# A change to a kernel

A Trainium2 kernel in raw Bass. Each change is traced through the code before it is run; then its result is given, and at the end why.

## The inputs

From the reference program:

~~~python
D_MODEL = 1024
BATCH = 1
SEQ = 512
DEPTH = 1
N_MEM = 256
EPS = 1e-6
GLA_HEADS = 4
GLA_DK = D_MODEL // (2 * GLA_HEADS)
GLA_DV = D_MODEL // GLA_HEADS
GLA_RANK = 16
GLA_GATE_NORM = 16.0
GLA_CHUNK = 64
DSA_HEADS = 8
DSA_KV_HEADS = 2
DSA_HD = D_MODEL // DSA_HEADS
IDX_HEADS = 8
IDX_DIM = 64
TOPK_MAX = 256
Q_BLOCK = 128
REL_BUCKETS = 32
REL_MAX_DIST = 128
X_HEADS = 4
X_HD = D_MODEL // X_HEADS
N_BRANCH = 3
SPLIT_SIZES = (
    GLA_HEADS * GLA_DK,
    GLA_HEADS * GLA_DK,
    GLA_HEADS * GLA_DV,
    GLA_RANK,
    GLA_HEADS * GLA_DV,
    DSA_HEADS * DSA_HD,
    DSA_KV_HEADS * DSA_HD,
    DSA_KV_HEADS * DSA_HD,
    IDX_HEADS * IDX_DIM,
    IDX_DIM,
    IDX_HEADS,
    DSA_HEADS * DSA_HD,
    X_HEADS * X_HD,
    X_HEADS * X_HD,
    N_BRANCH * D_MODEL,
)
W_IN_COLS = 11352
DEPTH_2 = 2
N_A_LAYERS = DEPTH_2 // 2
N_B_LAYERS = DEPTH_2 - N_A_LAYERS
HEAD_DIM = 64
ROPE_THETA = 10000.0
MLSTM_HEADS = 4
MLSTM_DQK = MLSTM_DV // 2
MLSTM_CHUNK = 64
def setup_inputs(seed=0):
    out = dict(first_inputs(seed))
    for name, value in second_inputs(seed + 1).items():
        if name != "x":
            out[name + "_2"] = value
    return out
def setup_inputs(seed=0):
    import zlib
    import numpy as np
    out = dict(_drawn_inputs(seed))
    spreads = {}
    factors = {'g_mem': 5.444,
     'g_mem_2': 3.64,
     'sinks_b_2': 27.334,
     'b_gla_a': 3.147,
     'g_gla': 2.872,
     'g_mlstm_out_2': 3.06,
     'g_kv_2': 8.0}
    for name, (base, spread) in spreads.items():
        noise = np.random.default_rng([zlib.crc32(name.encode()), seed]).standard_normal(out[name].shape)
        drawn = base * np.exp(spread * noise) if base else spread * noise
        out[name] = __import__('jax').numpy.asarray(drawn.astype(out[name].dtype))
    for name, factor in factors.items():
        out[name] = (out[name] * factor).astype(out[name].dtype)
    return out
~~~

## The kernel

This version passes the check below. Parts that the changes do not touch are left out, as marked.

~~~python
import math
from contextlib import ExitStack
import numpy as np
import concourse.bass as bass
from concourse import mybir
F32 = mybir.dt.float32
F32R = mybir.dt.float32r
I32 = mybir.dt.int32
U32 = mybir.dt.uint32
ALU = mybir.AluOpType
ACT = mybir.ActivationFunctionType
AX = mybir.AxisListType
P = 128
D = 1024
T = 512
NT = T // P
KT = D // P
C = 256
M = 256
# ... lines 20 to 26 left out
ML_H, ML_DK, ML_DV = 4, 96, 192
SOFTCAP = 15.0
SW_H, SW_KV, SW_HD = 12, 4, 64
MEM_H, MEM_HD = 4, 64
# ... lines 31 to 41 left out
V_PRE, V_MEM, V_GLA, V_MIX0, V_FFN0, V_KV, V_MIX1, V_FFN1, V_MEM0, V_MEM1 = (
# ... lines 43 to 57 left out
def slots():
    out = []
    def full(w, col, r0=0, rt=KT, n=C):
        out.append([(w, r0, rt, col, n, 0)])
    def run(w, col, n, **k):
        for c in range(0, n, C):
            full(w, col + c, **k)
# ... lines 65 to 84 left out
    for c in range(4):
        full("w_in", O_GATES + 2 * D + C * c)
        full("w_x_out", C * c)
# ... lines 88 to 98 stand in the diff
            for c in range(3):
                out.append([("w_in_b", 0, KT, 64 * SWA_ORDER[4 * c + i], 64, 64 * i) for i in range(4)])
            full("w_in_b", 768)
# ... lines 102 to 112 left out
class Waits:
    def __init__(self, eng, chain):
        self.eng, self.chain, self.at, self.links = eng, chain, {}, 0
    def next(self, sem, by=1):
        self.at[sem.name] = self.at.get(sem.name, 0) + by
        self.eng.wait_ge(sem, self.at[sem.name])
    def link(self, instruction):
        self.links += 1
        instruction.then_inc(self.chain, 1)
        self.eng.wait_ge(self.chain, self.links)
def build(nc, stream, x_in, mem_in, mem2_in, consts, cols, gposts, wup, gmlb, pos_in, line, out):
    ctx = ExitStack()
    with ctx:
# ... lines 126 to 129 left out
            def place(tensor, at, shape, dt=F32):
                with ExitStack() as inner:
                    if at:
                        inner.enter_context(nc.sbuf_tensor(f"before_{tensor}", [P, int(at * 256)], F32))
                    return inner.enter_context(nc.sbuf_tensor(tensor, shape, dt))
# ... lines 135 to 140 left out
        K = sb("K", [P, K_ALL])
        V = sb("V", [P, V_COLS])
        gpost = sb("gpost", [P, D])
        small = sb("small", [P, 512])
        place, close = region("H", 32)
# ... lines 146 to 152 stand in the diff
        close()
        place, close = region("XR", 16)
        X = place("X", 0, [P, NT, D])
# ... lines 156 to 159 left out
        place, close = region("R", 99)
        yhi = place("yhi", 0, [P, KT, T], F32R)
        ylo = place("ylo", 16, [P, KT, T], F32R)
        merged = place("merged", 32, [P, KT, T])
# ... lines 164 to 170 stand in the diff
        ztmp = place("ztmp", 48, [P, 2, T])
        gsig = place("gsig", 52, [P, 2, T])
# ... lines 173 to 199 left out
        mk = place("mk", 64, [P, 8, M])
        mv = place("mv", 72, [P, 2, D])
        xo = place("xo", 80, [P, 8, T])
# ... lines 203 to 210 stand in the diff
        mv2 = place("mv2", 79, [P, 2, M])
        lq = place("lq", 32, [P, ML_H, T])
        lk = place("lk", 40, [P, ML_H, T])
        lv = place("lv", 48, [P, NT, ML_H, ML_DV + 1])
        lo = place("lo", 61, [P, NT, 768])
        mq = place("mq", 73, [P, 2, T])
# ... lines 217 to 235 stand in the diff
        slg = place("slg", 89, [P, 2, NT, C])
        spt = place("spt", 81, [P, 7, P])
        cs = place("cs", 97, [P, 2, NT, 32])
# ... lines 239 to 243 left out
        PS = ctx.enter_context(nc.psum_tensor("PS", [P, 8, 512], F32))
        def col(tensor, a, n=1):
            return tensor[:, a:a + n]
        ident = K[:, K_ID:K_ID + P]
        u64 = K[:, K_U64:K_U64 + P]
        u128 = K[:, K_U128:K_U128 + P]
# ... lines 250 to 252 left out
        lcm = K[:, K_LCM:K_LCM + P]
# ... lines 254 to 256 left out
        epsc = K[:, K_EPS:K_EPS + 1]
        ss = small[:, 0:16]
        root = small[:, 16:32]
# ... lines 260 to 266 left out
        lgt = small[:, 136:168].rearrange("p (t g) -> p t g", t=NT)
        lex = small[:, 184:200].rearrange("p (t h) -> p t h", t=NT)
        lgf = small[:, 200:216].rearrange("p (t h) -> p t h", t=NT)
        bi = small[:, 216:280].rearrange("p (s j h) -> p s j h", s=4, j=4)
        rstd16 = small[:, 280:296]
# ... lines 272 to 274 left out
        posf = small[:, 312:316]
        posi = small[:, 316:320].bitcast(I32)
        lden = small[:, 320:324]
# ... lines 278 to 286 stand in the diff
            return S[name]
        raw_ready = [sem(f"raw_ready{p}") for p in range(2)]
# ... lines 289 to 291 left out
        pair_free = [sem(f"pair_free{p}") for p in range(2)]
# ... lines 293 to 309 left out
        def _(pe):
# ... lines 311 to 321 left out
            def gemm_features(hi, lo, groups=(0, P), tokens=T, arrival=None):
                nonlocal n, m
                slot_begin()
                p = n % 2
                for g, c in enumerate(groups):
                    for k in range(KT):
                        if arrival and g == 0:
                            arrival(k)
                        last = three(PS[:, 2 * (m % 2) + g, 0:tokens], k, KT,
                                     (whi[:, p, k, c:c + P], wlo[:, p, k, c:c + P]), (hi[:, k, :], lo[:, k, :]))
                last.then_inc(slot_used[p], 1)
                n, m = n + 1, m + 1
            def gemm_tokens(hi, lo, width=C, tiles=NT, arrival=None):
                nonlocal n, m
                slot_begin()
                p = n % 2
                for t in range(tiles):
                    out_ = PS[:, 2 * (m % 2) + t // 2, (t % 2) * C:(t % 2) * C + width]
                    for k in range(KT):
                        if arrival and t == 0:
                            arrival(k)
                        last = three(out_, k, KT, (hi[:, k, t * P:t * P + P], lo[:, k, t * P:t * P + P]),
                                     (whi[:, p, k, 0:width], wlo[:, p, k, 0:width]))
                last.then_inc(slot_used[p], 1)
                n, m = n + 1, m + 1
# ... lines 347 to 352 stand in the diff
                for t in range(tiles):
                    w.next(ready)
                    for k in range(KT):
                        last = nc.tensor.matmul(PS[:, k, t * P:t * P + P], src[:, t, k * P:k * P + P], diagonals[:, t, :],
                                                start=True, stop=True)
                        if t == tiles - 1:
                            last.then_inc(S["norm_turned"], 1)
                w.next(S["hlo_ready"], 4)
            def normed(k):
# ... lines 362 to 588 left out
                        n += 1
                w.next(S["ffo_free"], 2)
# ... lines 591 to 636 stand in the diff
                    w.next(S["y_lo"])
                for t in range(NT):
                    if k == 0:
                        w.next(S["hm_done"])
                    last = nc.tensor.transpose(PS[:, 4 + k % 4, t * P:t * P + P],
                                               hm[:, t].rearrange("p h d -> p (h d)")[:, k * P:k * P + P], ident)
# ... lines 643 to 672 stand in the diff
                for t in range(NT):
# ... lines 674 to 699 left out
        def _(act):
            w = Waits(act, S["act_chain"])
            n = m = 0
            def copy(out_, in_, scale=1.0, func=ACT.Copy):
                return nc.scalar.activation(out_, in_, func, scale=scale)
# ... lines 705 to 710 left out
            def pair():
                return PS[:, 2 * (m % 2):2 * (m % 2) + 2, :]
            def pair_tokens():
                return pair().rearrange("p b (u c) -> p (b u) c", u=2)
            def taken(instruction):
                nonlocal n, m
                instruction.then_inc(pair_free[m % 2], 1)
                split(n + 2)
                n, m = n + 1, m + 1
            def computed():
                act.wait_ge(slot_used[n % 2], n // 2 + 1)
            def store_features(dst, c, scale=1.0, tokens=T):
                computed()
                taken(copy(dst[:, 2 * c:2 * c + 2, :], pair()[:, :, 0:tokens], scale))
            def store_tokens(dst, c, scale=1.0, tiles=NT, func=ACT.Copy):
                computed()
                taken(copy(dst[:, :, c * C:(c + 1) * C], pair_tokens()[:, 0:tiles, :], scale, func))
            def passed():
                nonlocal n, m
                split(n + 2)
                n, m = n + 1, m + 1
            def row_roots(src, junk, tiles, out_, arrival, signal):
                for t in range(tiles):
                    arrival(t)
                    w.link(nc.scalar.activation(junk[:, t], src[:, t], ACT.Square, accum_out=ss[:, out_ + t:out_ + t + 1]))
                    nc.scalar.activation(root[:, out_ + t:out_ + t + 1], ss[:, out_ + t:out_ + t + 1], ACT.Sqrt, bias=epsc,
                                         scale=1.0 / D).then_inc(S[signal], 1)
            def new_roots(o):
                row_roots(X, o, NT, 4, lambda t: w.next(S["x_new"]), "norm_root")
            def memory_roots(src, junk, loads):
                row_roots(src, junk, 2, 8, lambda t: act.wait_ge(S["mem_loaded"], 16 * loads), "mem_root")
            def upper(gain, hi, ks=range(KT)):
                for k in ks:
                    w.next(S["norm_turned"])
                    copy(hi[:, k, :], PS[:, k, 0:hi.shape[2]], V[:, gain + k:gain + k + 1]).then_inc(S["hhi_ready"], 1)
# ... lines 746 to 756 left out
            def mixed(junk):
                for c in range(4):
                    computed()
# ... lines 760 to 768 stand in the diff
            def z_products(o):
# ... lines 770 to 773 left out
            def output_upper(o, c):
                w.next(S["z_prod"])
                copy(yhi[:, 2 * c:2 * c + 2, :], o[:, 2 * c:2 * c + 2, :]).then_inc(S["y_hi"], 1)
            def merge(last=False):
                for c in range(4):
                    computed()
                    if c:
                        act.wait_ge(pair_free[(m + 1) % 2], (m + 1) // 2)
                    taken(copy(gsig[:, :, :], pair(), func=ACT.Sigmoid))
                    passed()
                    if last:
                        w.next(S["merged_ready"])
                        copy(dhi[:, 2 * c:2 * c + 2, :], merged[:, 2 * c:2 * c + 2, :]).then_inc(S["y_hi"], 1)
# ... lines 787 to 798 left out
            def memory_attention(heads, cross, dst):
                p_, pt_ = (xp, xpt) if cross else (xp2, xpt2)
                def exps(h):
                    for t in range(NT):
                        last = nc.scalar.activation(p_[:, h % 2, t, :],
                                                    PS[:, 2 * (h % 2) + t // 2, (t % 2) * C:(t % 2) * C + C], ACT.Exp,
                                                    bias=nmax[:, h % 2, t:t + 1], accum_out=psum_[:, h % 2, t:t + 1])
# ... lines 806 to 877 left out
            def exps(u):
                L = (u // 4 + 1) * P
                for i in range(2):
                    last = nc.scalar.activation(lg[:, u % 2, i, 0:L], lg[:, u % 2, i, 0:L], ACT.Exp,
                                                bias=nmax[:, u % 2, i:i + 1], accum_out=psum_[:, u % 2, i:i + 1])
# ... lines 883 to 886 left out
            def output(u):
                qt, heads = u // 4, 2 * (u % 4)
# ... lines 889 to 904 left out
            def feed_forward(gain):
# ... lines 906 to 912 left out
                with act.Fori(0, FFT // 2) as i:
                    act.wait_ge(slot_used[sg], i + (kg + 1))
                    copy(fs[:, :, :], PS[:, 2 * pg:2 * pg + 2, :], func=ACT.Silu).then_inc(pair_free[pg], 1)
# ... lines 916 to 931 left out
                o_roots()
# ... lines 933 to 982 stand in the diff
            for ks in (range(4), range(4, KT)):
                split_before = w.at[S["norm_turned"].name] + ks[0]
                upper(V_KV, hhi, ks)
                for i, k in enumerate(ks):
# ... lines 987 to 1006 stand in the diff
                                         accum_out=psum_[:, h % 2, t:t + 1])
                return nc.scalar.activation(esink[:, h % 2, :], nmax[:, h % 2, :], ACT.Exp, bias=V[:, V_SINK + h:V_SINK + h + 1])
# ... lines 1009 to 1019 left out
        def _(dve):
# ... lines 1021 to 1027 left out
            def pair():
                return PS[:, 2 * (m % 2):2 * (m % 2) + 2, :]
            def passed(count=1):
                nonlocal n, m
                for _ in range(count):
                    split(n + 2)
                    n, m = n + 1, m + 1
            def stored():
                for b in range(2):
                    dve.wait_ge(pair_free[b], (m + 1 - b) // 2)
# ... lines 1038 to 1041 left out
            def memory_diagonals():
                for t in range(2):
                    diagonal(t, mdiag, 8, S["mem_root"], S["mdiag_ready"])
            def lower(gain, hi, lo, ks=range(KT)):
                for k in ks:
                    w.next(S["hhi_ready"])
                    V_.scalar_tensor_tensor(lo[:, k, :], PS[:, k, 0:hi.shape[2]], V[:, gain + k:gain + k + 1],
                                            hi[:, k, :], ALU.mult, ALU.subtract).then_inc(S["hlo_ready"], 1)
            def take_output(o, c, banks, free):
                w.next(S["o_sq"])
                if c == 3:
                    V_.tensor_reduce(ss[:, 0:NT], part[:, :, :], AX.X, ALU.add).then_inc(S["o_sum"], 1)
                V_.tensor_tensor(o[:, :, c * C:(c + 1) * C], banks,
                                 gpost[:, c * C:(c + 1) * C].unsqueeze(1).broadcast_to([P, NT, C]), ALU.mult).then_inc(free, 1)
# ... lines 1056 to 1061 left out
            def residual(o, more=True):
                w.next(S["o_root"])
                w.link(V_.reciprocal(rstd[:, 0:NT], root[:, 0:NT]))
                for t in range(NT):
                    V_.scalar_tensor_tensor(X[:, t], o[:, t], rstd[:, t:t + 1], X[:, t], ALU.mult, ALU.add).then_inc(S["x_new"], 1)
                    if more and t:
# ... lines 1068 to 1078 stand in the diff
                    .then_inc(S["y_lo"], 1)
            def z_products(o):
                for c in range(4):
                    oc = o[:, 2 * c:2 * c + 2, :]
                    dve.wait_ge(pair_free[m % 2], m // 2 + 1)
                    V_.tensor_tensor(oc, oc, ztmp[:, :, :], ALU.mult).then_inc(S["z_prod"], 1)
                    passed()
                    output_lower(o, c)
            def merge(branch):
                nonlocal n, m
                for c in range(4):
                    mc = merged[:, 2 * c:2 * c + 2, :]
                    dve.wait_ge(pair_free[m % 2], m // 2 + 1)
                    passed()
                    dve.wait_ge(slot_used[n % 2], n // 2 + 1)
                    if branch == 0:
                        last = V_.tensor_tensor(mc, pair(), gsig[:, :, :], ALU.mult)
                        last.then_inc(pair_free[m % 2], 1)
# ... lines 1097 to 1111 left out
            def attention(units, p, count, peaks, sink=False):
                def scale(u):
# ... lines 1114 to 1257 left out
            def feed_forward(gain, loads, more=True):
# ... lines 1259 to 1264 left out
                with dve.Fori(0, FFT // 2) as i:
# ... lines 1266 to 1271 left out
                    V_.tensor_copy(small[:, 336:337], fa[:, 0, 0:1]).then_inc(S["ffn_a"], 1)
# ... lines 1273 to 1276 left out
                    V_.tensor_tensor(wlo[:, su], raw[:, su], whi[:, su], ALU.subtract).then_inc(lo_ready[su], 1)
# ... lines 1278 to 1288 left out
            dve.wait_ge(S["x_again"], 16)
            residual(o_mix)
# ... lines 1291 to 1299 stand in the diff
            w.next(S["gate_abs"])
# ... lines 1301 to 1350 stand in the diff
            for ks in (range(4), range(4, KT)):
# ... lines 1352 to 1362 stand in the diff
                                    inv.unsqueeze(1).broadcast_to([P, NT, 32]), ALU.mult))
            for j in range(2):
# ... lines 1365 to 1368 left out
                w.link(V_.scalar_tensor_tensor(arg, kf, -TURN[2], arg, ALU.mult, ALU.add))
                if j == 0:
# ... lines 1371 to 1395 stand in the diff
                V_.tensor_tensor(slg[:, b, 0, P:C], ps_[:, 0, P:C], swa[:, P:C], ALU.add)
                w.link(V_.tensor_tensor(slg[:, b, 1:NT], ps_[:, 1:NT, :], swa.unsqueeze(1).broadcast_to([P, NT - 1, C]), ALU.add))
# ... lines 1398 to 1407 left out
        def _(pool):
            w = Waits(pool, S["pool_chain"])
            def gain(i):
                if i:
                    pool.wait_ge(S["x_new"], NT * i)
                pool.dma_start(gpost[:, :], gposts[i:i + 1, :].broadcast_to([P, D])).then_inc(S["gpost_loaded"], 16)
            gain(0)
            w.next(S["line_ready"])
            pool.dma_start(bass.AP(line.tensor, 0, [[LINE_HEAD, DSA_H], [LINE + 1, P], [1, 384]]),
                           linet[:, :].unsqueeze(1).broadcast_to([DSA_H, P, 384])).then_inc(S["line_stored"], 16)
# ... lines 1418 to 1427 left out
            pool.dma_start(memx[:, :, :], mem_in.rearrange("(t p) d -> p t d", p=P)).then_inc(S["mem_loaded"], 16)
            gain(1)
            pool.dma_start(memxa[:, :, :], mem2_in.rearrange("(t p) d -> p t d", p=P)).then_inc(S["mem_loaded"], 16)
            pool.dma_start(gmb[:, :], gmlb.broadcast_to([P, 768])).then_inc(S["gml_loaded"], 16)
            gain(2)
            gain(3)
            pool.dma_start(memx[:, :, :], mem2_in.rearrange("(t p) d -> p t d", p=P)).then_inc(S["mem_loaded"], 16)
            gain(4)
        @block.sync
        def _(sp):
            for t in range(NT):
                sp.dma_start(X[:, t, :], x_in[t * P:t * P + P, :]).then_inc(S[f"x_loaded{t}"], 16)
# ... lines 1440 to 1489 left out
        for name, row, tiles, column, width, place in pieces:
# ... lines 1491 to 1493 left out
    for at, v in ((V_PRE, a["g_pre"][0]), (V_MEM, a["g_mem"][0]), (V_GLA, a["g_gla"][0]),
                  (V_MIX0, a["g_mix_pre_2"][0]), (V_FFN0, a["g_ffn_pre_2"][0]), (V_KV, a["g_kv_2"]),
                  (V_MIX1, a["g_mix_pre_2"][1]), (V_FFN1, a["g_ffn_pre_2"][1]),
                  (V_MEM0, a["g_mem_2"][0]), (V_MEM1, a["g_mem_2"][1])):
# ... lines 1498 to 1521 left out
~~~

## The check

Each version is built for the chip and then run in the instruction-level simulator with its race detector on. The run must end, and the outputs must be finite and agree with the reference within bounds. A version can fail by a data race, a semaphore race, a deadlock, NaN or inf, wrong values, a read of memory that it has not written, or a refusal by the build. The simulator fills memory that was never written with NaN and refuses most reads of bytes that still belong to an earlier tile. The race detector takes semaphore waits and drains, with what follows from them, as order. Queue order serves between TensorE's matmuls and transposes, except in the row-tile case below; on another engine it does not order a compute instruction's write after an earlier compute instruction's read, whatever the distance. It also counts as data races, when nothing orders them, two engines on one PSUM bank and 32-partition quadrant, reads included; two matmuls from different row tiles of one tiling mode into one bank and quadrant; and two Pool instructions in which different Q7 cores both read or both write the same 16 partitions, the cores being counted from each operand's start partition. A wait on an engine's compute instruction covers its earlier compute instructions. Most reads of SBUF or PSUM bytes last written under another tensor's name are refused, padding included.

## Change 1, to the kernel above

~~~diff
--- before.py
+++ after.py
@@ -88,11 +88,12 @@
     run("w_o", 0, 1024)
     for layer in range(2):
         if layer == 0:
-            for c in range(8):
+            full("w_in_a", 2304, n=8)
+            for c in range(4):
                 full("w_in_a", 192 * c, n=192)
-            run("w_in_a", 1536, 768)
-            full("w_in_a", 2304, n=8)
-            full("w_in_a", 2312)
+            for h in range(ML_H):
+                full("w_in_a", 192 * (4 + h), n=192)
+                full("w_in_a", 1536 + C * h if h < 3 else 2312)
         else:
             full("w_kv", 0)
             full("w_kv", 256)
@@ -146,7 +147,6 @@
         hhi = place("hhi", 0, [P, KT, T], F32R)
         hlo = place("hlo", 16, [P, KT, T], F32R)
         o_ffn = place("o_ffn", 0, [P, NT, D])
-        hm = place("hm", 0, [P, NT, ML_H, ML_DV])
         xp2 = place("xp2", 16, [P, 2, NT, M])
         xpt2 = place("xpt2", 24, [P, 2, T])
         mo = place("mo", 28, [P, 2, T])
@@ -164,7 +164,7 @@
         dhi = place("dhi", 64, [P, KT, T], F32R)
         dlo = place("dlo", 80, [P, KT, T], F32R)
         diag = place("diag", 88, [P, NT, P])
-        mdiag = place("mdiag", 90, [P, 2, P])
+        mdiag = place("mdiag", 96, [P, 2, P])
         junk1 = place("junk1", 0, [P, NT, C])
         junk2 = place("junk2", 92, [P, NT, C])
         o_mix = place("o_mix", 48, [P, NT, D])
@@ -203,8 +203,8 @@
         memx = place("memx", 64, [P, 2, D])
         memxa = place("memxa", 0, [P, 2, D])
         memj = place("memj", 72, [P, 2, D])
-        mhi = place("mhi", 8, [P, KT, M], F32R)
-        mlo = place("mlo", 16, [P, KT, M], F32R)
+        mhi = place("mhi", 0, [P, KT, M], F32R)
+        mlo = place("mlo", 8, [P, KT, M], F32R)
         xp = place("xp", 0, [P, 2, NT, M])
         xpt = place("xpt", 8, [P, 2, T])
         mk2 = place("mk2", 77, [P, 2, M])
@@ -217,19 +217,22 @@
         gT = place("gT", 81, [P, T])
         lw = place("lw", 81, [P, T])
         Lb = place("Lb", 83, [P, ML_H, T])
-        at = place("at", 8, [P, 2, NT, T])
+        at = place("at", 8, [P, NT, T])
+        hm = place("hm", 16, [P, NT, ML_H, ML_DV])
+        yahi = place("yahi", 32, [P, KT, T], F32R)
+        yalo = place("yalo", 0, [P, KT, T], F32R)
         ljunk = place("ljunk", 94, [P, ML_DV])
         gmb = place("gmb", 91, [P, 768])
         bhi = place("bhi", 0, [P, KT, T], F32R)
         blo = place("blo", 16, [P, KT, T], F32R)
         sk = place("sk", 32, [P, NT, C])
         sv = place("sv", 36, [P, NT, C])
-        sq = place("sq", 40, [P, NT, 768])
+        sq = place("sq", 40, [P, 3, NT, C])
         qrT = place("qrT", 40, [P, 6, T])
         mqb = place("mqb", 52, [P, 2, T])
-        ra = place("ra", 56, [P, 768])
-        rb = place("rb", 59, [P, 768])
-        sqr = place("sqr", 62, [P, NT, 768])
+        ra = place("ra", 56, [P, NT, C])
+        rb = place("rb", 92, [P, NT, C])
+        sqr = place("sqr", 62, [P, 3, NT, C])
         so = place("so", 62, [P, 6, T])
         skr = place("skr", 81, [P, NT, C])
         krT = place("krT", 85, [P, 2, T])
@@ -278,9 +281,9 @@
         blast = small[:, 324:332]
         def seen(qt):
             return maskt[:, sum(MASK_COLS[:qt - 1]):sum(MASK_COLS[:qt])]
-        def score_bank(h, s):
-            bank, at_ = ((0, 0), (1, 0), (2, 0), (1, 384))[s]
-            return PS[:, 3 * (h % 2) + bank, at_:at_ + T - s * P]
+        def score_bank(s):
+            bank, at_ = ((4, 0), (5, 0), (6, 0), (5, 384))[s]
+            return PS[:, bank, at_:at_ + T - s * P]
         S = {}
         def sem(name):
             S[name] = ctx.enter_context(nc.semaphore(name))
@@ -347,6 +350,8 @@
             def stored():
                 for b in range(2):
                     pe.wait_ge(pair_free[b], (m + 1 - b) // 2)
+            def all_but_last_stored():
+                pe.wait_ge(pair_free[m % 2], m // 2)
             def turn_normed(src, diagonals, ready):
                 stored()
                 tiles = diagonals.shape[1]
@@ -591,46 +596,46 @@
             def memory_parts(q_):
                 return lambda h: [(q_, mk2, (slice(MEM_HD * (h % 2), MEM_HD * (h % 2) + MEM_HD), h // 2))]
             turn_normed(X, diag, S["diag_ready"])
-            for c in range(4):
-                gemm_features(hhi, hlo, groups=(0, ML_DK), arrival=None if c else normed)
-            for c in range(4):
-                gemm_tokens(hhi, hlo, width=ML_DV)
-            for c in range(3):
-                gemm_tokens(hhi, hlo)
-            gemm_features(hhi, hlo, groups=(0,))
-            gemm_features(hhi, hlo)
-            turn_normed(memxa, mdiag, S["mdiag_ready"])
-            gemm_features(mhi, mlo, tokens=M, arrival=normed)
-            gemm_tokens(mhi, mlo, tiles=2)
-            stored()
-            for t in range(NT):
-                last = nc.tensor.transpose(PS[:, 4, t * 8:t * 8 + 8], gT[0:8, t * P:t * P + P], ident[0:8, 0:8])
-            last.then_inc(S["gt_turned"], 1)
-            w.next(S["logf_ready"])
-            nc.tensor.matmul(PS[:, 4, 0:16], u128, small[:, 200:216], start=True, stop=True).then_inc(S["cl_psum"], 1)
+            gemm_features(hhi, hlo, groups=(0,), arrival=normed)
+            for c in range(4):
+                gemm_features(hhi, hlo, groups=(0, ML_DK))
+                if c == 1:
+                    for t in range(NT):
+                        last = nc.tensor.transpose(PS[:, 4, t * 8:t * 8 + 8], gT[0:8, t * P:t * P + P], ident[0:8, 0:8])
+                    last.then_inc(S["gt_turned"], 1)
+                elif c == 2:
+                    w.next(S["logf_ready"])
+                    nc.tensor.matmul(PS[:, 4, 0:16], u128, small[:, 200:216], start=True, stop=True).then_inc(S["cl_psum"], 1)
             w.next(S["bi_ready"])
             for h in range(ML_H):
                 for t in range(NT):
                     last = nc.tensor.matmul(PS[:, 4 + h, t * P:t * P + P], lgf[:, t, h:h + 1].broadcast_to([P, P]), u128,
                                             start=True, stop=True)
             last.then_inc(S["lb_psum"], 1)
-            w.next(S["lb_ready"])
-            for h in range(-1, ML_H):
-                if h + 1 < ML_H:
-                    for s in range(NT):
-                        last = nc.tensor.matmul(score_bank(h + 1, s), lk[0:ML_DK, h + 1, s * P:s * P + P], lq[0:ML_DK, h + 1, s * P:T],
-                                                start=True, stop=True)
-                    last.then_inc(S["lsc_psum"], 1)
-                if h >= 0:
-                    w.next(S["at_ready"])
-                    if h:
-                        w.next(S["hm_ready"])
-                    for t in range(NT):
-                        for s in range(t + 1):
-                            last = nc.tensor.matmul(PS[:, 6 + t // 2, (t % 2) * C:(t % 2) * C + ML_DV + 1],
-                                                    at[:, h % 2, s, t * P:t * P + P], lv[:, s, h, :], start=(s == 0), stop=(s == t))
-                    last.then_inc(S["num_psum"], 1)
+            for h in range(ML_H):
+                gemm_tokens(hhi, hlo, width=ML_DV)
+                w.next(S["hm_ready"] if h else S["lb_ready"])
+                all_but_last_stored()
+                for s in range(NT):
+                    last = nc.tensor.matmul(score_bank(s), lk[0:ML_DK, h, s * P:s * P + P], lq[0:ML_DK, h, s * P:T],
+                                            start=True, stop=True)
+                last.then_inc(S["lsc_psum"], 1)
+                if h < 3:
+                    gemm_tokens(hhi, hlo)
+                else:
+                    gemm_features(hhi, hlo)
+                all_but_last_stored()
+                w.next(S["at_ready"])
+                for t in range(NT):
+                    for s in range(t + 1):
+                        last = nc.tensor.matmul(PS[:, 6 + t // 2, (t % 2) * C:(t % 2) * C + ML_DV + 1],
+                                                at[:, s, t * P:t * P + P], lv[:, s, h, :], start=(s == 0), stop=(s == t))
+                last.then_inc(S["num_psum"], 1)
             w.next(S["hm_ready"])
+            turn_normed(memxa, mdiag, S["mdiag_ready"])
+            gemm_features(mhi, mlo, tokens=M, arrival=normed)
+            gemm_tokens(mhi, mlo, tiles=2)
+            stored()
             memory_attention(MEM_H, memory_parts(mq), mv2, False)
             for k in range(6):
                 if k >= 4:
@@ -643,30 +648,35 @@
                 last.then_inc(S["hm_turned"], 1)
             w.next(S["y_lo"], 5)
             for c in range(4):
-                gemm_tokens(yhi, ylo)
+                gemm_tokens(yahi, yalo)
             feed_forward()
             turn_normed(X, diag, S["diag_ready"])
             w.next(S["hlo_ready"], 4)
             gemm_tokens(hhi, hlo, arrival=normed)
             gemm_tokens(hhi, hlo)
+            def turn_rotated(i):
+                w.next(S["rope_done"])
+                for j in range(2):
+                    b = 2 * i + j
+                    if b >= 4:
+                        w.next(S["rot_copied"])
+                    for t in range(NT):
+                        src = (sqr[:, i - 1] if i else skr)[:, t, j * P:j * P + P]
+                        last = nc.tensor.transpose(PS[:, 4 + b % 4, t * P:t * P + P], src, ident)
+                    last.then_inc(S["rope_turned"], 1)
+            turn_rotated(0)
             w.next(S["hlo_ready"], 4)
-            for c in range(3):
+            gemm_tokens(bhi, blo)
+            for c in range(1, 3):
                 gemm_tokens(bhi, blo)
+                turn_rotated(c)
             gemm_features(bhi, blo)
+            turn_rotated(3)
+            w.next(S["rot_copied"], 4)
             turn_normed(memx, mdiag, S["mdiag_ready"])
             gemm_features(mhi, mlo, tokens=M, arrival=normed)
             gemm_tokens(mhi, mlo, tiles=2)
             stored()
-            for b in range(8):
-                if b >= 4:
-                    w.next(S["rot_copied"])
-                for t in range(NT):
-                    if b == 0:
-                        w.next(S["rope_done"])
-                    src = skr[:, t, b * P:b * P + P] if b < 2 else sqr[:, t, (b - 2) * P:(b - 1) * P]
-                    last = nc.tensor.transpose(PS[:, 4 + b % 4, t * P:t * P + P], src, ident)
-                last.then_inc(S["rope_turned"], 1)
-            w.next(S["rot_copied"], 4)
             def logits(h, bank):
                 place_, kv = SWA_ORDER.index(h), h // 3
                 r = slice(SW_HD * (kv % 2), SW_HD * (kv % 2) + SW_HD)
@@ -760,9 +770,9 @@
                     o_squares(c, pair_tokens(), junk)
                     passed()
                 o_roots()
-            def split_output(src, count, at=0):
+            def split_output(src, count, at=0, hi=yhi):
                 for c in range(count):
-                    copy(yhi[:, at + 2 * c:at + 2 * c + 2, :], src[:, 2 * c:2 * c + 2, :]).then_inc(S["y_hi"], 1)
+                    copy(hi[:, at + 2 * c:at + 2 * c + 2, :], src[:, 2 * c:2 * c + 2, :]).then_inc(S["y_hi"], 1)
             def z_gate(c):
                 computed()
                 taken(copy(zbuf[:, 2 * c:2 * c + 2, :], pair(), func=ACT.Silu))
@@ -933,50 +943,48 @@
             new_roots(o_mix)
             upper(V_MIX0, hhi)
             memory_roots(memxa, memj, 2)
+            computed()
+            taken(copy(gT[0:8, :], pair()[0:8, 0, :]))
             for c in range(4):
                 computed()
                 dst = (lq if c < 2 else lk)[0:ML_DK, 2 * (c % 2):2 * (c % 2) + 2, :]
                 taken(copy(dst, pair()[0:ML_DK], 1.0 if c < 2 else ML_DK ** -0.5))
+                if c == 1:
+                    w.next(S["gate_soft"])
+                    copy(lgt[:, :, :], lgt[:, :, :], 1.0 / SOFTCAP, ACT.Tanh).then_inc(S["gate_abs"], 1)
+                    w.next(S["gate_exp"])
+                    w.link(copy(lex[:, :, :], lgt[:, :, 4:8], func=ACT.Abs))
+                    w.link(copy(lex[:, :, :], lex[:, :, :], -1.0, ACT.Exp))
+                    nc.scalar.activation(lex[:, :, :], lex[:, :, :], ACT.Ln, bias=1.0).then_inc(S["la_exp"], 1)
+            w.next(S["lb_psum"])
+            copy(Lb[:, :, :], PS[:, 4:8, :]).then_inc(S["lb_ready"], 1)
             for h in range(ML_H):
                 computed()
                 taken(copy(lv[:, :, h, 0:ML_DV], pair_tokens()[:, :, 0:ML_DV]))
-            for c in range(3):
-                store_tokens(lo, c, func=ACT.Sigmoid)
-            computed()
-            taken(copy(gT[0:8, :], pair()[0:8, 0, :]))
-            store_features(mq, 0, MEM_HD ** -0.5)
+                w.next(S["lw_arg"])
+                for s in range(NT):
+                    for j in range(s, NT):
+                        js = slice(j * P, j * P + P)
+                        src, bias = (at[:, s, js], 0.0) if j == s else (Lb[:, h, js], bi[:, s, j, h:h + 1])
+                        last = nc.scalar.activation(at[:, s, js], src, ACT.Exp, bias=bias)
+                last.then_inc(S["lw_exp"], 1)
+                if h < 3:
+                    store_tokens(lo, h, func=ACT.Sigmoid)
+                else:
+                    store_features(mq, 0, MEM_HD ** -0.5)
+                w.next(S["hm_ready"])
+                for t in range(NT):
+                    w.link(nc.scalar.activation(ljunk[:, :], hm[:, t, h, :], ACT.Square,
+                                                accum_out=ss[:, 4 * t + h:4 * t + h + 1]))
+            nc.scalar.activation(root[:, 0:16], ss[:, 0:16], ACT.Sqrt, bias=epsc, scale=1.0 / ML_DV).then_inc(S["hm_root"], 1)
             upper(V_MEM0, mhi)
             store_features(mk2, 0, tokens=M)
             store_tokens(mv2, 0, tiles=2)
-            w.next(S["gate_soft"])
-            copy(lgt[:, :, :], lgt[:, :, :], 1.0 / SOFTCAP, ACT.Tanh).then_inc(S["gate_abs"], 1)
-            w.next(S["gate_exp"])
-            w.link(copy(lex[:, :, :], lgt[:, :, 4:8], func=ACT.Abs))
-            w.link(copy(lex[:, :, :], lex[:, :, :], -1.0, ACT.Exp))
-            nc.scalar.activation(lex[:, :, :], lex[:, :, :], ACT.Ln, bias=1.0).then_inc(S["la_exp"], 1)
-            w.next(S["lb_psum"])
-            copy(Lb[:, :, :], PS[:, 4:8, :]).then_inc(S["lb_ready"], 1)
-            for h in range(-1, ML_H):
-                if h + 1 < ML_H:
-                    w.next(S["lw_arg"])
-                    b_ = (h + 1) % 2
-                    for s in range(NT):
-                        for j in range(s, NT):
-                            js = slice(j * P, j * P + P)
-                            src, bias = (at[:, b_, s, js], 0.0) if j == s else (Lb[:, h + 1, js], bi[:, s, j, h + 1:h + 2])
-                            last = nc.scalar.activation(at[:, b_, s, js], src, ACT.Exp, bias=bias)
-                    last.then_inc(S["lw_exp"], 1)
-                if h >= 0:
-                    w.next(S["hm_ready"])
-                    for t in range(NT):
-                        w.link(nc.scalar.activation(ljunk[:, :], hm[:, t, h, :], ACT.Square,
-                                                    accum_out=ss[:, 4 * t + h:4 * t + h + 1]))
-            nc.scalar.activation(root[:, 0:16], ss[:, 0:16], ACT.Sqrt, bias=epsc, scale=1.0 / ML_DV).then_inc(S["hm_root"], 1)
             memory_attention(MEM_H, False, mo)
             for k in range(6):
                 w.next(S["hm_turned"])
-                copy(yhi[:, k, :], PS[:, 4 + k % 4, :]).then_inc(S["y_hi"], 1)
-            split_output(mo, 1, at=6)
+                copy(yahi[:, k, :], PS[:, 4 + k % 4, :]).then_inc(S["y_hi"], 1)
+            split_output(mo, 1, at=6, hi=yahi)
             mixed(junk2)
             feed_forward(V_FFN0)
             new_roots(o_ffn)
@@ -987,20 +995,26 @@
                     act.wait_ge(S["hlo_ready"], split_before + i + 1)
                     copy(bhi[:, k, :], PS[:, k, :], V[:, V_MIX1 + k:V_MIX1 + k + 1]).then_inc(S["hhi_ready"], 1)
             memory_roots(memx, memj, 3)
+            for j in range(2):
+                w.next(S["rope_arg"])
+                copy(cs[:, j], cs[:, j], func=ACT.Sin).then_inc(S["rope_sin"], 1)
+            def store_rotated(i):
+                for j in range(2):
+                    w.next(S["rope_turned"])
+                    b = 2 * i + j
+                    copy(qrT[:, b - 2, :] if i else krT[:, b, :], PS[:, 4 + b % 4, :]).then_inc(S["rot_copied"], 1)
             store_tokens(sk, 0)
             store_tokens(sv, 0)
-            for c in range(3):
-                store_tokens(sq, c, SW_HD ** -0.5)
+            store_rotated(0)
+            store_tokens(sq[:, 0], 0, SW_HD ** -0.5)
+            for c in range(1, 3):
+                store_tokens(sq[:, c], 0, SW_HD ** -0.5)
+                store_rotated(c)
             store_features(mqb, 0, MEM_HD ** -0.5)
+            store_rotated(3)
             upper(V_MEM1, mhi)
             store_features(mk2, 0, tokens=M)
             store_tokens(mv2, 0, tiles=2)
-            for j in range(2):
-                w.next(S["rope_arg"])
-                copy(cs[:, j], cs[:, j], func=ACT.Sin).then_inc(S["rope_sin"], 1)
-            for b in range(8):
-                w.next(S["rope_turned"])
-                copy(krT[:, b, :] if b < 2 else qrT[:, b - 2, :], PS[:, 4 + b % 4, :]).then_inc(S["rot_copied"], 1)
             def exps(h):
                 for t in range(NT):
                     nc.scalar.activation(slg[:, h % 2, t, :], slg[:, h % 2, t, :], ACT.Exp, bias=nmax[:, h % 2, t:t + 1],
@@ -1068,11 +1082,11 @@
                         diagonal(t - 1, diag, 4, S["norm_root"], S["diag_ready"])
                 if more:
                     diagonal(NT - 1, diag, 4, S["norm_root"], S["diag_ready"])
-            def split_output(src, count, at_=0):
+            def split_output(src, count, at_=0, hi=yhi, lo_=ylo):
                 for c in range(count):
                     w.next(S["y_hi"])
-                    V_.tensor_tensor(ylo[:, at_ + 2 * c:at_ + 2 * c + 2, :], src[:, 2 * c:2 * c + 2, :],
-                                     yhi[:, at_ + 2 * c:at_ + 2 * c + 2, :], ALU.subtract).then_inc(S["y_lo"], 1)
+                    V_.tensor_tensor(lo_[:, at_ + 2 * c:at_ + 2 * c + 2, :], src[:, 2 * c:2 * c + 2, :],
+                                     hi[:, at_ + 2 * c:at_ + 2 * c + 2, :], ALU.subtract).then_inc(S["y_lo"], 1)
             def output_lower(o, c):
                 w.next(S["y_hi"])
                 V_.tensor_tensor(ylo[:, 2 * c:2 * c + 2, :], o[:, 2 * c:2 * c + 2, :], yhi[:, 2 * c:2 * c + 2, :], ALU.subtract)\
@@ -1291,9 +1305,7 @@
             lower(V_MIX0, hhi, hlo)
             memory_diagonals()
             V_.memset(lv[:, :, :, ML_DV:ML_DV + 1], 1.0).then_inc(S["ones_ready"], 1)
-            passed(13)
-            lower(V_MEM0, mhi, mlo)
-            passed(2)
+            passed(3)
             w.next(S["gt_turned"])
             V_.tensor_tensor(lgt, PS[:, 4, 0:32].rearrange("p (t g) -> p t g", t=NT),
                              V[:, V_BG:V_BG + 8].unsqueeze(1).broadcast_to([P, NT, 8]), ALU.add).then_inc(S["gate_soft"], 1)
@@ -1301,50 +1313,56 @@
             V_.tensor_scalar(lgt, lgt, SOFTCAP, None, ALU.mult).then_inc(S["gate_exp"], 1)
             w.next(S["la_exp"])
             V_.scalar_tensor_tensor(lgf, lgt[:, :, 4:8], 0.0, lex, ALU.min, ALU.subtract).then_inc(S["logf_ready"], 1)
+            passed()
             w.next(S["cl_psum"])
             for t in range(NT):
                 last = V_.tensor_tensor(bi[:, t, t, :], lgt[:, t, 0:4], PS[:, 4, 4 * t:4 * t + 4], ALU.subtract)
             last.then_inc(S["bi_ready"], 1)
             w.next(S["bi_ready"])
+            passed()
             w.next(S["lb_ready"])
             for s in range(NT):
                 for j in range(s + 1, NT):
                     w.link(V_.tensor_tensor(bi[:, s, j, :], bi[:, s, j - 1, :], Lb[:, :, j * P - 1], ALU.add))
-            for h in range(-1, ML_H):
-                if h + 1 < ML_H:
-                    aw = at[:, (h + 1) % 2]
-                    for s in range(NT):
-                        ssl = slice(s * P, s * P + P)
-                        last = V_.scalar_tensor_tensor(aw[:, s, ssl], Lb[:, h + 1, ssl], bi[:, s, s, h + 1:h + 2], lcm, ALU.add, ALU.add)
-                    last.then_inc(S["lw_arg"], 1)
-                if h >= 0:
-                    w.next(S["num_psum"])
-                    num = PS[:, 6:8, :].rearrange("p b (u c) -> p (b u) c", u=2)
-                    w.link(V_.tensor_copy(lden.unsqueeze(2), num[:, :, ML_DV:ML_DV + 1]))
-                    w.link(V_.scalar_tensor_tensor(lden, lden, -1.0, lden, ALU.mult, ALU.max))
-                    w.link(V_.tensor_scalar(lden, lden, 1.0, None, ALU.max))
-                    w.link(V_.reciprocal(lden, lden))
-                    V_.tensor_tensor(hm[:, :, h, :], num[:, :, 0:ML_DV], lden.unsqueeze(2).broadcast_to([P, NT, ML_DV]), ALU.mult)\
-                        .then_inc(S["hm_ready"], 1)
-                if h + 1 < ML_H:
-                    w.next(S["lw_exp"])
-                    w.next(S["lsc_psum"])
-                    for s in range(NT):
-                        last = V_.tensor_tensor(aw[:, s, s * P:T], aw[:, s, s * P:T], score_bank(h + 1, s), ALU.mult)
-                    last.then_inc(S["at_ready"], 1)
+            for h in range(ML_H):
+                for s in range(NT):
+                    ssl = slice(s * P, s * P + P)
+                    last = V_.scalar_tensor_tensor(at[:, s, ssl], Lb[:, h, ssl], bi[:, s, s, h:h + 1], lcm, ALU.add, ALU.add)
+                last.then_inc(S["lw_arg"], 1)
+                passed()
+                w.next(S["lw_exp"])
+                w.next(S["lsc_psum"])
+                for s in range(NT):
+                    last = V_.tensor_tensor(at[:, s, s * P:T], at[:, s, s * P:T], score_bank(s), ALU.mult)
+                last.then_inc(S["at_ready"], 1)
+                if h == 3:
+                    dve.wait_ge(S["gml_loaded"], 16)
+                    stored()
+                    for t in range(NT):
+                        w.link(V_.tensor_tensor(lo[:, t, :], lo[:, t, :], gmb[:, :], ALU.mult))
+                passed()
+                w.next(S["num_psum"])
+                num = PS[:, 6:8, :].rearrange("p b (u c) -> p (b u) c", u=2)
+                w.link(V_.tensor_copy(lden.unsqueeze(2), num[:, :, ML_DV:ML_DV + 1]))
+                w.link(V_.scalar_tensor_tensor(lden, lden, -1.0, lden, ALU.mult, ALU.max))
+                w.link(V_.tensor_scalar(lden, lden, 1.0, None, ALU.max))
+                w.link(V_.reciprocal(lden, lden))
+                V_.tensor_tensor(hm[:, :, h, :], num[:, :, 0:ML_DV], lden.unsqueeze(2).broadcast_to([P, NT, ML_DV]), ALU.mult)\
+                    .then_inc(S["hm_ready"], 1)
+            lower(V_MEM0, mhi, mlo)
             w.next(S["hm_root"])
             w.link(V_.reciprocal(rstd16, root[:, 0:16]))
-            dve.wait_ge(S["gml_loaded"], 16)
             for t in range(NT):
-                hr = hm[:, t].rearrange("p h d -> p (h d)")
-                w.link(V_.tensor_tensor(hm[:, t], hm[:, t], rstd16[:, 4 * t:4 * t + 4].unsqueeze(2).broadcast_to([P, 4, ML_DV]), ALU.mult))
-                w.link(V_.tensor_tensor(hr, hr, gmb[:, :], ALU.mult))
-                V_.tensor_tensor(hr, hr, lo[:, t, :], ALU.mult).then_inc(S["hm_done"], 1)
+                for h in range(ML_H):
+                    last = V_.scalar_tensor_tensor(hm[:, t, h, :], hm[:, t, h, :], rstd16[:, 4 * t + h:4 * t + h + 1],
+                                                   lo[:, t, h * ML_DV:(h + 1) * ML_DV], ALU.mult, ALU.mult)
+                last.then_inc(S["hm_done"], 1)
+            passed(2)
             memory_attention(MEM_H, False)
             for k in range(6):
                 w.next(S["y_hi"])
-                V_.tensor_tensor(ylo[:, k, :], PS[:, 4 + k % 4, :], yhi[:, k, :], ALU.subtract).then_inc(S["y_lo"], 1)
-            split_output(mo, 1, at_=6)
+                V_.tensor_tensor(yalo[:, k, :], PS[:, 4 + k % 4, :], yahi[:, k, :], ALU.subtract).then_inc(S["y_lo"], 1)
+            split_output(mo, 1, at_=6, hi=yahi, lo_=yalo)
             mixed(2)
             residual(o_mix)
             feed_forward(V_FFN0, 3)
@@ -1352,11 +1370,8 @@
                 lower(V_KV, hhi, hlo, ks)
                 lower(V_MIX1, bhi, blo, ks)
             memory_diagonals()
-            passed(6)
-            lower(V_MEM1, mhi, mlo)
-            passed(2)
-            ang, arg = ra[:, 0:128].rearrange("p (t d) -> p t d", t=NT), ra[:, 128:256].rearrange("p (t d) -> p t d", t=NT)
-            ki, kf = rb[:, 0:128].bitcast(I32).rearrange("p (t d) -> p t d", t=NT), ra[:, 256:384].rearrange("p (t d) -> p t d", t=NT)
+            ang, arg, ki, kf = (b_[:, 0, i:i + 128].rearrange("p (t d) -> p t d", t=NT)
+                                for b_, i in ((ra, 0), (ra, 128), (rb.bitcast(I32), 0), (rb, 128)))
             dve.wait_ge(S["pos_loaded"], 16)
             w.link(V_.tensor_copy(posf, posi))
             w.link(V_.tensor_tensor(ang, posf.unsqueeze(2).broadcast_to([P, NT, 32]),
@@ -1371,25 +1386,28 @@
                     w.link(V_.tensor_scalar(arg, arg, math.pi / 2, None, ALU.add))
                 V_.tensor_scalar(cs[:, j], arg, PI_IN, -PI_IN, ALU.min, ALU.max).then_inc(S["rope_arg"], 1)
                 w.next(S["rope_sin"])
-            stored()
-            for t in range(NT):
-                for heads, src, dst in ((SW_KV, sk, skr), (SW_H, sq, sqr)):
-                    x = src[:, t].rearrange("p (h a d) -> p h a d", a=2, d=32)
-                    y = dst[:, t].rearrange("p (h a d) -> p h a d", a=2, d=32)
-                    width = heads * SW_HD
-                    xc = ra[:, 0:width].rearrange("p (h a d) -> p h a d", a=2, d=32)
-                    xs = rb[:, 0:width].rearrange("p (h a d) -> p h a d", a=2, d=32)
-                    sin = cs[:, 1, t, :].unsqueeze(1).broadcast_to([P, heads, 32])
-                    V_.tensor_tensor(ra[:, 0:width].rearrange("p (h d) -> p h d", d=32), src[:, t].rearrange("p (h d) -> p h d", d=32),
-                                     cs[:, 0, t, :].unsqueeze(1).broadcast_to([P, 2 * heads, 32]), ALU.mult)
-                    V_.tensor_tensor(xs[:, :, 0, :], x[:, :, 1, :], sin, ALU.mult)
-                    w.link(V_.tensor_tensor(xs[:, :, 1, :], x[:, :, 0, :], sin, ALU.mult))
-                    V_.tensor_tensor(y[:, :, 0, :], xc[:, :, 0, :], xs[:, :, 0, :], ALU.subtract)
-                    last = V_.tensor_tensor(y[:, :, 1, :], xc[:, :, 1, :], xs[:, :, 1, :], ALU.add)
-                    if heads == SW_KV:
-                        w.link(last)
-                last.then_inc(S["rope_done"], 1)
+            def rotate(src, dst):
+                stored()
+                w4 = "p t (h a d) -> p t h a d"
+                x, y, xc, xs = (b_.rearrange(w4, a=2, d=32) for b_ in (src, dst, ra, rb))
+                cos = cs[:, 0].unsqueeze(2).broadcast_to([P, NT, 8, 32])
+                sin = cs[:, 1].unsqueeze(2).broadcast_to([P, NT, 4, 32])
+                V_.tensor_tensor(ra[:, :, :].rearrange("p t (h d) -> p t h d", d=32), src.rearrange("p t (h d) -> p t h d", d=32),
+                                 cos, ALU.mult)
+                V_.tensor_tensor(xs[:, :, :, 0, :], x[:, :, :, 1, :], sin, ALU.mult)
+                w.link(V_.tensor_tensor(xs[:, :, :, 1, :], x[:, :, :, 0, :], sin, ALU.mult))
+                V_.tensor_tensor(y[:, :, :, 0, :], xc[:, :, :, 0, :], xs[:, :, :, 0, :], ALU.subtract)
+                V_.tensor_tensor(y[:, :, :, 1, :], xc[:, :, :, 1, :], xs[:, :, :, 1, :], ALU.add).then_inc(S["rope_done"], 1)
                 w.next(S["rope_done"])
+            passed()
+            rotate(sk[:, :, :], skr[:, :, :])
+            passed()
+            for c in range(3):
+                passed()
+                rotate(sq[:, c], sqr[:, c])
+            passed()
+            lower(V_MEM1, mhi, mlo)
+            passed(2)
             def peaks(h):
                 b, ps_ = h % 2, PS[:, 2 * (h % 2):2 * (h % 2) + 2, :].rearrange("p b (u c) -> p (b u) c", u=2)
                 V_.memset(slg[:, b, 0, 0:P], NEG)
~~~

### Trace

1. Hunks in order.
- Slot list: `w_in_a` order becomes the gate (n=8), four 192-wide slots, then a v slot paired with an o or mq slot per head.
- `hm` moves from region H to R at 16. `mdiag` moves from 90 to 96. `mhi`/`mlo` move from 8/16 to 0/8.
- `at` loses its double buffer. `yahi` (32) and `yalo` (0) are new. `sq`, `ra`, `rb`, `sqr` are reshaped and `rb` moves to 92.
- `score_bank` becomes fixed on banks 4 to 6.
- PE: new `all_but_last_stored`, gate work between gemms, scores between gemms, memory after the heads, and `turn_rotated` between the projections of layer 1.
- ACT and DVE: matching reorder, `split_output` takes its buffers, `rotate` works per 256 columns, and `lower(V_MEM1…)` moves after the rotations.

2. Slot order against consumers. PE consumes gate, 4 feature groups (`lq`, `lk`), then per head v and o, with mq (2312) last. The list gives 2304, 192·0..3, then 192·4 and 1536, up to 192·7 and 2312. The 15 gemms of the layer's input and memory agree with DVE: `passed(3)`, 1, 1, 8 in the heads, then `passed(2)`. This closes.

3. Gate path. Does PE transpose `gT` before ACT writes it? The transpose follows gemm c=1, third in the sequence, which reuses the pair of banks the gate group used. `slot_begin` is left out, so its wait is unseen, but reuse of the pair needs `pair_free` of the gate copy. Bank 4 goes transpose, then DVE's `lgt` read, then `logf_ready`, then the `cl_psum` matmul, then `bi_ready`, then the four Lb banks. ACT's `copy(Lb…)` increments `lb_ready`, which PE takes at h=0. Pair groups stay in banks 0 to 3. No collision shows.

4. Head loop with single `at` (R 8..16 KiB) and `score_bank`. For h=0: PE waits `lb_ready`, scores go to banks 4, 5, 6, DVE multiplies them after `lw_exp` and `lsc_psum`, then `at_ready`. PE writes numerators to banks 6 and 7 only after `at_ready`, so DVE has finished with the scores in bank 6. For h=1: scores wait `hm_ready`, after DVE read the numerators. DVE's next write of `at` follows `w.next(S["num_psum"])`, and ACT's exponentials follow `lw_arg`. The h=3 trip repeats this. PE takes `hm_ready` three times inside and once after, four against four. `all_but_last_stored` leaves at most the latest group unstored, so `lv` for head h is stored before the numerators. This closes.

5. Could that loop lock up? At head h, ACT stores v, then waits `lw_arg`. DVE issues `lw_arg` before `passed()`, and that split follows ACT's `taken`. PE's o gemm needs a slot two groups ahead, already split. ACT then stores o and waits `hm_ready`, which rests on `at_ready` and the numerators, neither waiting on that ACT step. At h=3 DVE's `stored()` asks for groups already passed, ending at v3. No cycle.

6. Space in R for layer 0 of the second model: `memxa` 0..8, `at` 8..16, `hm` 16..28, `lq`/`lk` 32..48, `lv` 48..60.06, `lo` 61..73, `mq` 73..77, `Lb` 83..91, `gmb` 91..94, `mdiag` 96..97. These are disjoint.

7. `mhi` at 0 lies over `memxa`, its own source. Does `upper` destroy columns still to be turned? `mhi[:, k]` is 1 KiB. `norm_turned` k is raised in the last tile, t=1, so tile 0 (0..4 KiB) is finished when k=0 arrives. `mhi[:, 4]` covers tile 1 column blocks 0 and 1, finished by k=4. `mhi[:, 7]` covers blocks 6 and 7, finished at k=7. A wait covers earlier PE instructions, so this closes. `mlo` over `at` follows the numerators through `norm_turned` and `hhi_ready`. `yahi` over `lq`/`lk` and `yalo` over `mhi`/`mlo` come after the hm transposes, which follow every reader. In the earlier cross-attention, hidden lines 173 to 199 prevent a complete overlap check.

8. Layer 1 rotations. `sq[:, c]` is at 40+4c and `qrT` is over it. `store_rotated(1)` writes `qrT[:, 0:2]` at 40..44, which is `sq[:, 0]`. It waits `rope_turned`, which follows `rope_done`, raised after `rotate(sq[:, 0]…)` read it. c=2 and the last trip (48..52) go the same way. The `rot_copied` waits are 1 each for b=4..7, then 4, eight against eight. `krT` 85..89 overlaps `diag` 88..90, already turned.

9. What else lies under `sqr`? `sqr = place("sqr", 62, [P, 3, NT, C])` is 3·4·256·4 = 12288 bytes, 62..74 KiB. `memx = place("memx", 64, [P, 2, D])` is 8192 bytes, 64..72 KiB. The printed lines between the two placements contain no `close()`, so both are in the same region. Thus `sqr[:, 0]` (62..66) takes the first 2 KiB of `memx`, `sqr[:, 1]` (66..70) the middle, and `sqr[:, 2]` (70..74) the end.

10. When is `memx` last read? Pool loads `mem2_in` into it after `gain(3)`. ACT squares it in `memory_roots(memx, memj, 3)`, and DVE builds `mdiag`. On PE, `turn_normed(memx, mdiag, S["mdiag_ready"])` now comes after `turn_rotated(3)`. That call waits the fourth `rope_done`, raised by `rotate(sq[:, 2], sqr[:, 2])`. All three parts of `sqr` have therefore been written when PE reads `memx`. Before the change, memory was turned first and the rotation followed, so the overlap was harmless.

11. Does a later load refresh `memx`? Only `gain(4)` follows on Pool. ACT waits `mem_loaded` at 48 before its roots, so this load is complete before `mem_root`, `memory_diagonals()` and the rotations. The overwrite happens on every schedule.

12. Is it first seen as a race? DVE's `sqr` writes follow ACT's reads of `memx` through `mem_root`, since `memory_diagonals()` comes earlier on DVE. PE's read follows the writes through `rope_done`. Everything is ordered, so the read is an ordered read of bytes last written under `sqr`.

13. Remaining places. `rb` 92..96 and `mdiag` 96..97 lie under `slg` (89..97), but `slg` is first written after memory has been turned and the rotations waited for. `kf` in `rb[:, 0, 128:256]` and `ki` in 0..128 do not meet. `rb.bitcast` and `rearrange` are called on handles; the printed code does not settle that form, and it remains a small build risk.

14. Weighing: the layer 0 reorder closes on printed lines. The certain fault is in layer 1: `turn_normed(memx, …)` reads 64..72 KiB after `rotate` wrote `sqr` there, properly ordered. The simulator should refuse the first such matmul, at tile 0, as a read of another tensor's bytes; finite wrong values would be the result without that refusal.

Verdict before the run: it reads memory that it has not written, or goes out of bounds (chance of passing: 3 in 100).

### Result

The version read memory that it had not written, or went out of bounds.

~~~text
RuntimeError: Attempt to read data for sbuf tensor memx (id: 112) accessed memory that's potentially conflicting with
  - sqr (line 135, 
~~~

## Trying a fix

Steps 9 and 10 found this fault: the message, cut after `line 135,`, names `memx` (id 112) as the tensor read and `sqr` as the conflict. The repair must keep `memx` intact until its turn; region H offers 12 KiB once `hhi` is spent, so the interleaved rotations stay.

~~~diff
--- before.py
+++ after.py
@@ -151,4 +151,5 @@
         xpt2 = place("xpt2", 24, [P, 2, T])
         mo = place("mo", 28, [P, 2, T])
+        sqr = place("sqr", 0, [P, 3, NT, C])
         close()
         place, close = region("XR", 16)
@@ -233,5 +234,4 @@
         ra = place("ra", 56, [P, NT, C])
         rb = place("rb", 92, [P, NT, C])
-        sqr = place("sqr", 62, [P, 3, NT, C])
         so = place("so", 62, [P, 6, T])
         skr = place("skr", 81, [P, NT, C])
~~~

`sqr` now occupies 0..12 KiB of H, below `xp2` at 16. Its first write follows `stored()` for the first `sq` group, hence PE's last read of `hhi`; the transposes finish before H is refilled. `memx` stays whole in R. No space is added. The remaining risk is a second fault, likely in left-out placements or waits, that the refused read hid; the printed counts balance, so passing is favoured. Chance of passing: 83 in 100.

The patched version passed the check.

The run confirms the placement; the patched version was not run on a chip. The patch cures the fault: `sqr` no longer shares bytes with `memx`, and no wait was added or moved, so the interleaved rotations stay. It gives up no part of the change, only 12 KiB of H that stood free after the `hhi` gemms. Moving layer 1's copy of the memory there instead, loaded after those gemms, would be another place to mend. The run tested both hunks together.

## Why change 1 failed

The rule that decides the case comes from the check: most reads of SBUF or PSUM bytes last written under another tensor's name are refused, however well the accesses are ordered, and this matmul's read of `memx` is one of them. Before the change, DVE ran `lower(V_MEM1, mhi, mlo)` before any write of `sqr`, and that call rests on PE's turn of the memory, so the overlap met only spent bytes.

A chip would be harmed (not run): by the code's own order, rotated queries would enter the matmul as memory rows and give wrong values.

The trace in hindsight. The forecast was right. Steps 9 to 11 decided it, and they hold. Steps 3 and 5 rest partly on the left-out `slot_begin` and `split`; step 12 rests on the left-out body of `diagonal`. Reaching the simulator settles step 13's doubt about `rb.bitcast` and `rearrange`. The layer 0 reorder of steps 2 to 7 stands unchanged in the patched version, whose pass answers the doubts of steps 3, 5 and 7 for the simulator. It does not test step 12, because the overlap is gone there; for that step there is only the first run, which reported a refused read and not a race.

To carry over. When a change moves the last read of a buffer behind other work, compare its byte range with every buffer that work writes, because an overlap that the old order made harmless can become an ordered overwrite.
